# A change to a kernel

A Trainium2 kernel in raw Bass. Each change is traced through the code before it is run; then its result is given, and at the end why.

## The inputs

From the reference program:

~~~python
D_MODEL = 1024
BATCH = 1
SEQ = 1024
DEPTH = 1
GRID_W = 64
CTX_LEN = 256
RWKV_WIDTH = 512
RWKV_HEAD = 64
RWKV_HEADS = RWKV_WIDTH // RWKV_HEAD
DECAY_LORA = 32
AAA_LORA = 32
GATE_LORA = 96
DIFF_WIDTH = D_MODEL - RWKV_WIDTH
DIFF_HEAD = 64
DIFF_HEADS = DIFF_WIDTH // (2 * DIFF_HEAD)
D_FF = 2816
CONV_W = 3
Q_BLOCK = 128
ROPE_THETA = 10000.0
NORM_EPS = 1e-6
LN_X_EPS = 64e-5
SUBLN_EPS = 1e-5
ATTN_SCALE = DIFF_HEAD ** -0.5
RWKV_SPLITS = (RWKV_WIDTH, 2 * RWKV_WIDTH, 3 * RWKV_WIDTH,
               3 * RWKV_WIDTH + DECAY_LORA, 3 * RWKV_WIDTH + DECAY_LORA + AAA_LORA)
RWKV_COLS = 3 * RWKV_WIDTH + DECAY_LORA + AAA_LORA + GATE_LORA
DIFF_QK = DIFF_HEADS * 2 * DIFF_HEAD
DIFF_V = DIFF_HEADS * 2 * DIFF_HEAD
IN_COLS = RWKV_COLS + 2 * DIFF_QK + DIFF_V
N_META = 16
FOURIER_GROUPS = 4
FOURIER_GROUP_DIM = 128
FOURIER_WIDTH = FOURIER_GROUPS * FOURIER_GROUP_DIM
CONV_HEADS = 8
CONV_HEAD_DIM = 64
CONV_WIDTH = CONV_HEADS * CONV_HEAD_DIM
CONV_TAPS = 3
def setup_inputs(seed=0):
    out = dict(first_inputs(seed))
    for name, value in second_inputs(seed + 1).items():
        if name != "x":
            out[name + "_2"] = value
    return out
def setup_inputs(seed=0):
    import zlib
    import numpy as np
    out = dict(_drawn_inputs(seed))
    spreads = {}
    factors = {'w2_fwd': 5.618,
     'a0_fwd': 8.0,
     'w2_bwd': 6.193,
     'a0_bwd': 8.0,
     'ln_x_w': 11.568,
     'ln_x_b': 29.327,
     'lam_q2': 7.03,
     'subln_w': 8.343,
     'ffn_conv_b': 3.419,
     'b_gates_2': 8.0,
     'conv_b_mix_2': 8.0,
     'g_mix_post_2': 3.672,
     'g_ffn_pre_2': 3.297,
     'conv_b_ffn_2': 7.119,
     'g_ffn_post_2': 16.993,
     'r_k': 3.762,
     'lam_k1': 2.829}
    for name, (base, spread) in spreads.items():
        noise = np.random.default_rng([zlib.crc32(name.encode()), seed]).standard_normal(out[name].shape)
        drawn = base * np.exp(spread * noise) if base else spread * noise
        out[name] = jnp.asarray(drawn.astype(out[name].dtype))
    for name, factor in factors.items():
        out[name] = (out[name] * factor).astype(out[name].dtype)
    return out
~~~

## The kernel

This version passes the check below. Parts that the changes do not touch are left out, as marked.

~~~python
import math
from contextlib import ExitStack, contextmanager
import numpy as np
import concourse.bass as bass
from concourse import mybir
ALU = mybir.AluOpType
ACT = mybir.ActivationFunctionType
AX = mybir.AxisListType
F32 = mybir.dt.float32
F32R = mybir.dt.float32r
P = 128
D = 1024
KD = D // P
SEQ = 1024
CTX = 256
ALL = CTX + SEQ
# ... lines 17 to 24 left out
PAIRS = RW // P
HEADS = 4
RWKV_COLS = 1696
CH = 64
NB = 4
BT = CH * NB
GRID_W = 64
KEYT = ALL // P
EM = math.exp(-0.5)
class Kit:
    def sem(self, name):
# ... lines 36 to 41 stand in the diff
            yield block
        if self.taken:
            nc.clear_and_free_semaphores(self.taken)
            nc.all_engine_barrier()
        self.taken = []
# ... lines 47 to 70 left out
    at, col, placed = 0, {}, []
    for name, src, n in rows:
# ... lines 73 to 81 left out
    def at(name, cols, offset, dt=F32, parts=P):
        n = int(np.prod(cols))
        k.top = max(k.top, offset + 4 * n)
        return nc.alloc_sbuf_tensor_at(name, [parts] + list(cols), dt, offset=base + offset)
    k.at = at
# ... lines 87 to 108 left out
    k.xs = [at(f"xs{s}", [1296], 32768 + 5184 * s) for s in range(2)]
# ... lines 110 to 119 left out
    for kk in range(KD):
        last = nc.tensor.matmul(k.psum[0:2, bank, :], k.silu_c[:, kk, :], w[:, kk, :],
                                start=(kk == 0), stop=(kk == KD - 1))
# ... lines 123 to 125 left out
        last = nc.tensor.matmul(k.psum[:, bank, c0 + 2 * j:c0 + 2 * j + 2], row[0:2, j * P:(j + 1) * P],
                                k.ident[0:2, 0:2], start=True, stop=True)
# ... lines 128 to 130 left out
class Front:
# ... lines 132 to 134 left out
        sem, at = k.sem, k.at
        self.nc, self.k = nc, k
        ins = k.ins
# ... lines 138 to 167 left out
    def load_tile(self, sp, n):
        src, r, at = self.tiles[n]
# ... lines 170 to 173 left out
        sp.dma_start(self.rows[j][:, :], src[r:r + P, :]).then_inc(self.row_landed[j], 16)
# ... lines 175 to 178 left out
    def sync(self, sp, first_weights):
# ... lines 180 to 183 left out
        for name, src, n, at in self.early:
            sp.dma_start(self.stage[at:at + n, 0, :], src).then_inc(self.early_landed, 16)
# ... lines 186 to 192 left out
        sp.dma_start(*tiles_of(k.x_dram, k.xT[:, :, CTX:ALL])).then_inc(self.x_stored, 16)
        for dst, src in ((k.halves, k.ins["halves_k"]), (k.id64, k.ins["id64_k"])):
            sp.dma_start(dst[:, :], src).then_inc(self.tables, 16)
        sp.wait_ge(self.summed, 4)
    def gpsimd(self, pool):
# ... lines 198 to 203 left out
        for name, src, n, at in self.late:
            pool.dma_start(self.stage[at % P:at % P + n, at // P, :], src).then_inc(self.late_landed, 16)
# ... lines 206 to 213 left out
        for kk in range(KD):
# ... lines 215 to 272 left out
    def scalar_late(self, act):
        nc, k = self.nc, self.k
        act.wait_ge(self.mod_kept, 5)
        for kk in range(KD):
# ... lines 277 to 282 left out
            nc.scalar.activation(k.h_hi[:, kk, :], self.hat(kk, 0, ALL), ACT.Copy).then_inc(self.high, 1)
    def vector_early(self, dve):
# ... lines 285 to 308 left out
        for kk in range(KD):
            nc.vector.tensor_tensor(self.hat(kk, 0, ALL), k.xT[:, kk, :], acc(k, 0, ALL), ALU.mult).then_inc(self.hatted, 1)
# ... lines 311 to 324 left out
        for c0, c1, gain, shift in self.sides(kk):
# ... lines 326 to 332 left out
    def vector_late(self, dve):
        nc, k = self.nc, self.k
        self.shift(dve, 0)
        for kk in range(KD):
# ... lines 337 to 340 left out
        cols = self.k.n_batches * P
# ... lines 342 to 350 left out
STEPS = 5 * PAIRS
FIRST_STEP = 5
# ... lines 353 to 358 left out
def projection_memory(nc, k):
    low, high = 43136, 186496
    k.set = [k.at(f"step_set{s}", [4, 512], low + 8192 * s) for s in range(2)]
    k.bon = [k.at(f"bonus_part{s}", [512], low + 16384 + 2048 * s) for s in range(2)]
    k.kx = [k.at(f"k_in{s}", [ALL], low + 20480 + 5120 * s) for s in range(2)]
    k.rr = k.at("r_in", [ALL], low + 30720)
# ... lines 365 to 373 left out
    k.lo_tmp = k.at("lora_low", [ALL], low + 30720)
    k.cos, k.sin = k.at("rope_cos", [SEQ], high), k.at("rope_sin", [SEQ], high + 4096)
    k.qk_hi = k.at("qk_hi", [ALL], high + 8192, F32R)
    k.qk_lo = k.at("qk_lo", [ALL], high + 13312, F32R)
    k.sqk = [k.at(f"k_squares{c}", [512], (high + 18432, high + 20480, 14336)[c]) for c in range(3)]
    k.kkp = k.at("kk_part", [512], high + 22528)
# ... lines 380 to 388 stand in the diff
    every = [(0, 512), (512, 512), (1024, 256)]
    tokens_first = [(CTX, 512), (CTX + 512, 512), (0, CTX)]
# ... lines 391 to 397 stand in the diff
    z_done, z_kept, a_done, a_kept = (sem(f"in_{n}") for n in ("z_done", "z_kept", "a_done", "a_kept"))
    gate_done, gate_kept, gate_stored = sem("in_gate_done"), sem("in_gate_kept"), [sem(f"in_gate_stored{s}") for s in range(2)]
    sq_ready, sums_done, sums_kept = (sem(f"in_{n}") for n in ("sq_ready", "sums_done", "sums_kept"))
    rep_ready, norm_done, kk_ready = (sem(f"in_{n}") for n in ("rep_ready", "norm_done", "kk_ready"))
    factor_ready, cum_done, exps_done, prod_done = (sem(f"in_{n}") for n in ("factor_ready", "cum_done", "exps_done", "prod_done"))
# ... lines 403 to 416 stand in the diff
    ropes_upto = lambda n: sum(1 for m in range(n + 1) if roped(m))
    v_stores_upto = lambda n: 16 * sum(1 for m in range(n % 2, n + 1, 2) if kind(m) == "V")
    at_tile_of = {t: n for n, t in enumerate(IN_TILES)}
    step_dmas = lambda g: 16 * sum(2 if m % 5 == 0 else 1 for m in range(g % 2, g + 1, 2))
# ... lines 421 to 423 left out
    segments = ((0, CTX, 0), (CTX, SEQ, CTX + 1))
    dest = lambda n: {"g": k.kx[1], "l": k.vv, "k": k.kx[IN_TILES[n][1] % 2], "r": k.rr, "v": k.vv}[kind(n)]
    conv_row = lambda n: {"g": 0, "l": 12, "r": 0, "k": 4, "v": 8}[kind(n)] + IN_TILES[n][1]
    for_scalar, for_vector = k.psum[:, 6, :], k.psum[:, 7, :]
# ... lines 428 to 433 stand in the diff
            def weights(n):
                c = w_cols(n)
# ... lines 436 to 439 left out
                sp.dma_start(k.gate_dram[i // 2][:, (i % 2) * 512:(i % 2) * 512 + 512], k.bon[i % 2][:, :]).then_inc(gate_stored[i % 2], 16)
            def store_step(g):
# ... lines 442 to 448 stand in the diff
            def store_centred(p, c):
                c0, m = PARTS[c]
                sp.wait_ge(centred, 3 * p + c + 1)
                sp.dma_start(k.vc_dram[p][:, c0:c0 + m], k.vst[:, 0:m]).then_inc(centred_stored, 16)
            def store_tile(n):
                h, m = IN_TILES[n][1], width(n)
                if kind(n) == "V":
                    sp.wait_ge(acc_read, n + 1)
                    sp.dma_start(k.v_dram[h], k.xs[n % 2][:, 0:ALL]).then_inc(v_stored[n % 2], 16)
                elif roped(n):
                    to = k.q_dram if kind(n) == "q" else k.k_dram
# ... lines 460 to 471 stand in the diff
                    store_bonus(p, 1)
                if not is_conv(n):
# ... lines 474 to 481 left out
            for n in range(TOTAL + 1):
                if n + 2 < TOTAL:
                    sp.wait_ge(w_low, n + 2)
# ... lines 485 to 497 stand in the diff
            for d, name in enumerate(("fwd", "bwd")):
# ... lines 499 to 504 left out
        def _(pe):
            mm = nc.tensor.matmul
# ... lines 507 to 528 left out
            def learning(g):
# ... lines 530 to 534 left out
                last.then_inc(a_done, 1)
                asked["a"] += 1
            def gate(i):
                p, half = divmod(i, 2)
                scalar_bank_free()
                if i == 0:
                    pe.wait_ge(consts, 1)
# ... lines 542 to 564 left out
            def mean(p, c):
# ... lines 566 to 568 left out
                mm(for_vector[:, 0:m], k.halves[:, :], k.vv[:, c0:c0 + m], start=True, stop=True).then_inc(mean_done, 1)
                asked["mean"] += 1
            def bonus(p, c):
                vector_bank_free()
                pe.wait_ge(bonus_in, 2 * p + c)
                mm(for_vector[:, :], k.halves[:, :], k.bon[c - 1][:, :], start=True, stop=True).then_inc(bonus_done, 1)
# ... lines 575 to 608 left out
            for n in range(1, TOTAL):
# ... lines 610 to 613 left out
                if n >= 2:
                    pe.wait_ge(acc_read, n - 1)
# ... lines 616 to 628 left out
        def _(act):
# ... lines 630 to 634 left out
            def xs_free(n):
# ... lines 636 to 638 left out
                if n >= 2 and kind(n - 2) == "V":
                    act.wait_ge(v_stored[n % 2], v_stores_upto(n - 2))
            def take_tile(n):
# ... lines 642 to 648 stand in the diff
                elif roped(n):
                    for j in range(4):
                        last = nc.scalar.activation(k.xs[s][quarters[j ^ 1], 0:SEQ], tokens(s)[quarters[j], :], ACT.Copy)
                    if kind(n) == "K":
                        act.wait_ge(worked, worked_upto(n - 1))
                        if kind(n - 1) == "V":
                            act.wait_ge(v_stored[(n - 1) % 2], v_stores_upto(n - 1))
                        last = nc.scalar.activation(k.xs[1 - s][:, SEQ:ALL], k.psum[:, 3 * s + 2, 0:CTX], ACT.Copy)
                    last.then_inc(turned, 1)
                else:
                    nc.scalar.activation(k.xs[s][:, 0:SEQ], tokens(s), ACT.Copy)
                    nc.scalar.activation(k.xs[s][:, SEQ:ALL], k.psum[:, 3 * s + 2, 0:CTX], ACT.Copy).then_inc(acc_read, 1)
            def rope_high(n):
                i = ropes_upto(n)
                act.wait_ge(rotated, i)
                if i > 1:
                    act.wait_ge(qk_stored, 32 * (i - 1))
                nc.scalar.activation(k.qk_hi[:, 0:width(n)], k.xs[1 - n % 2][:, 0:width(n)], ACT.Copy,
                                     scale=-0.125 if kind(n) == "q" else 1.0).then_inc(high, 1)
            def keep_rates(g):
                p, _, subs = step_subs(g)
                if g >= 2:
                    act.wait_ge(step_stored[g % 2], step_dmas(g - 2))
# ... lines 672 to 676 left out
            def keep_learning(g):
                p, c, subs = step_subs(g)
                act.wait_ge(a_done, g + 1)
# ... lines 680 to 684 left out
                if c and subs[0][0] == 0:
                    if p:
                        act.wait_ge(bonus_stored[c - 1], 16 * p)
# ... lines 688 to 726 left out
            for n in range(TOTAL):
# ... lines 728 to 732 left out
                if n == 0:
# ... lines 734 to 737 left out
                    nc.scalar.activation(k.kx[1][:, CTX:ALL], k.kx[1][:, CTX:ALL], ACT.Sigmoid).then_inc(gate_in, 1)
# ... lines 739 to 767 left out
        def _(dve):
            tt, stt = nc.vector.tensor_tensor, nc.vector.scalar_tensor_tensor
            def weight_low(n):
                dve.wait_ge(w_high, n + 1)
                tt(k.w_lo[:, n % 2, :], k.w_raw[:, 0, :], k.w_hi[:, n % 2, :].bitcast(F32), ALU.subtract).then_inc(w_low, 1)
            def repeat(p, c):
# ... lines 774 to 779 left out
                nc.vector.tensor_copy(k.rep[:, 0:m].rearrange("p (a b) -> p a b", b=CH),
                                      inv.unsqueeze(2).to_broadcast([P, m // CH, CH])).then_inc(rep_ready, 1)
# ... lines 782 to 805 left out
            def products(g):
                p, c, subs = step_subs(g)
                s = k.set[g % 2]
                kx, rr, kk = k.kx[p % 2], k.rr, k.kkp
# ... lines 810 to 827 left out
                if both:
                    tt(t, t, rr[:, c0:c0 + m], ALU.mult).then_inc(bonus_in, 1)
                dve.drain()
                for d, c0, m, o in subs:
                    q, dec = s[:, 2, o:o + m], s[:, 3, o:o + m]
                    if d == 0:
                        tt(q[:, 1:m], kk[:, 1:m], dec[:, 0:m - 1], ALU.mult)
                    else:
                        tt(q[:, 0:m - 1], kk[:, 0:m - 1], dec[:, 1:m], ALU.mult)
# ... lines 837 to 844 stand in the diff
                dve.wait_ge(bonus_done, 2 * p + c)
                stt(out=k.bon[c - 1][:, :], in0=for_vector[:, :], scalar=0.5, in1=k.vv[:, c0:c0 + m],
                    op0=ALU.mult, op1=ALU.mult).then_inc(bonus_kept, 1)
            def centre(p, c):
                c0, m = PARTS[c]
                dve.wait_ge(mean_done, 3 * p + c + 1)
                if 3 * p + c:
                    dve.wait_ge(centred_stored, 16 * (3 * p + c))
                stt(out=k.vst[:, 0:m], in0=for_vector[:, 0:m], scalar=-1.0 / CH, in1=k.vv[:, c0:c0 + m],
                    op0=ALU.mult, op1=ALU.add).then_inc(centred, 1)
            def conv(n):
# ... lines 856 to 859 left out
                dve.wait_ge(acc_read, n + 1)
                for c in (0, 1 + CTX, 2 + ALL):
                    nc.vector.memset(k.xs[s][:, c:c + 1], 0.0)
                if IN_TILES[n] == ("r", 0):
# ... lines 864 to 874 stand in the diff
                dve.drain()
            def rotate(n):
                s, i = n % 2, ropes_upto(n)
                turn, rot = k.xs[s][:, 0:SEQ], k.xs[1 - s][:, 0:SEQ]
                if i == 1:
                    dve.wait_ge(tables, 32)
                if kind(n - 1) == "V":
                    dve.wait_ge(v_stored[1 - s], v_stores_upto(n - 1))
# ... lines 883 to 885 left out
                tt(rot, tokens(s), k.cos[:, :], ALU.mult).then_inc(acc_read, 1)
                dve.drain()
                tt(rot, rot, turn, ALU.add).then_inc(rotated, 1)
# ... lines 889 to 902 left out
            nc.vector.memset(k.keep[:, 0:512:CH], 0.0).then_inc(consts, 1)
            for n in range(TOTAL):
# ... lines 905 to 938 left out
                if n == 3:
                    dve.wait_ge(lora_high, 1)
                    tt(k.lo_tmp[0:32, :], k.vv[0:32, :], k.lz[0:32, :].bitcast(F32), ALU.subtract)
                    tt(k.lo_tmp[32:64, :], k.vv[32:64, :], k.la[32:64, :].bitcast(F32), ALU.subtract).then_inc(lora_low, 1)
# ... lines 943 to 956 left out
    ins = k.ins
# ... lines 958 to 964 left out
class Direction:
    def __init__(self, u, kb, qv, m1, e, tt, x, w1, yg, h):
        self.u, self.kb, self.qv = u, kb, qv
        self.m1, self.e = m1, e
        self.tt, self.x = tt, x
        self.w1 = w1
        self.yg, self.h = yg, h
MOD_LATER = 32
MOD_COLS = 1024
def rwkv_memory(nc, k):
    k.ym_at = 180032
# ... lines 976 to 998 stand in the diff
    k.dir = [half(d) for d in range(2)]
    assert o[0] <= k.ym_at, o[0]
def head_sums(nc, k, bank, src, c0, tiles):
    for t in range(tiles):
        last = nc.tensor.matmul(k.psum[:, bank, 2 * t:2 * t + 2], src[:, c0 + t * P:c0 + (t + 1) * P],
# ... lines 1004 to 1006 left out
def rwkv(nc, k):
    rwkv_memory(nc, k)
    sem = k.sem
    U = CH * 4
    Q = 5
    sides = lambda e: slice(64 * e, 64 * e + 64)
    chunks = lambda x: x.rearrange("p (c n) -> p c n", c=NB)
    start_col = lambda q, d: 0 if q == 0 else (q * BT if d == 0 else (Q - q) * BT)
    G = Q * PAIRS
    pair = lambda g: divmod(g, Q)
    y_index = lambda g: (Q - 1) * (g // Q) + g % Q - 1
    chunk = lambda j, d: j if d == 0 else NB - 1 - j
    level_bank = [k.psum[:, d, :] for d in range(2)]
    h_bank = [k.psum[:, 2 + d, :] for d in range(2)]
    y_bank = k.psum[:, 4, :]
    pool_bank = lambda n: k.psum[:, 5 + n % 3, :]
    n_of = lambda q, item: ITEMS * q + item
    mod_cols = 16 * P
# ... lines 1025 to 1033 stand in the diff
    mod_added, mod_done = sem("scan_mod_added"), sem("scan_mod_done")
    cleared = sem("scan_cleared")
# ... lines 1036 to 1044 left out
    with k.stage(nc) as block:
        @block.sync
        def _(sp):
            def unit(g):
                p, q = pair(g)
# ... lines 1050 to 1066 stand in the diff
            for g in range(3, G):
                for d in range(2):
                    sp.wait_ge(g_kept[d], g - 2)
                unit(g)
# ... lines 1071 to 1081 left out
        def _(pool):
            for i in range(4 * KD):
# ... lines 1084 to 1087 left out
                pool.dma_start(k.mod_w[i % 3][:, :], w_mod[:, kk, c:c + MOD_COLS]).then_inc(mod_landed[i % 3], 16)
        @block.tensor
        def _(pe):
            mm = nc.tensor.matmul
# ... lines 1092 to 1113 left out
            def wide(q, d, e):
                s, v = k.dir[d], sides(e)
                u = s.u[q % 3]
                n = n_of(q, 4 * d + 2 + e)
                out = pool_bank(n)
# ... lines 1119 to 1126 stand in the diff
                n = n_of(q, 8 + d)
                out = pool_bank(n)
# ... lines 1129 to 1131 left out
                for c in range(NB):
# ... lines 1133 to 1163 left out
            def solve(q, d):
# ... lines 1165 to 1167 left out
                for c in range(NB):
                    for h in range(2):
                        u, e = sides(h), 1 - h
                        last = mm(b[u, c * P:(c + 1) * P], s.tt[u, 1 + q % 2, c, :], s.e[q % 2][u, c, 2 + e:5:2 - e, :],
                                  start=True, stop=True)
                last.then_inc(w_done[d], 1)
            def gather(q, d):
                s, b = k.dir[d], level_bank[d]
                pe.wait_ge(w_kept[d], q + 1)
# ... lines 1177 to 1183 stand in the diff
            def own(q, d):
                s, m1, turned = k.dir[d], k.dir[d].m1[q % 2], k.dir[d].e[q % 2]
                pe.wait_ge(w_kept[d], q + 1)
                if q:
                    pe.wait_ge(h_kept[d], NB * q)
                for j in range(NB):
# ... lines 1190 to 1204 left out
            def chain(q, j):
                for d in range(2):
# ... lines 1207 to 1211 left out
                    if q or j:
                        pe.wait_ge(h_kept[d], NB * q + j)
# ... lines 1214 to 1285 left out
            for half in range(2):
                scales(PAIRS - 1, half, level_bank[half])
        @block.vector
        def _(dve):
            def keep_wide(q, d, e):
                n = n_of(q, 4 * d + 2 + e)
# ... lines 1292 to 1300 stand in the diff
                dve.drain()
                for e in range(2):
                    u = sides(1 - e)
                    nc.vector.tensor_tensor(s.tt[u, 1 + q % 2], s.m1[q % 2][u, :, e, 0:CH],
                                            k.maskl[d][u, 0, :].unsqueeze(1).to_broadcast([64, NB, CH]), ALU.mult)
            def add_eye(q, d):
                s = k.dir[d]
# ... lines 1308 to 1310 left out
            def turn_first(q, d):
                s = k.dir[d]
                dve.drain()
                nc.vector.transpose(s.tt[:, 0].rearrange("p c n -> p (c n)"),
                                    s.tt[:, 1 + q % 2].rearrange("p c n -> p (c n)")).then_inc(t_ready[d], 1)
# ... lines 1316 to 1320 left out
            def update(q, d, level):
# ... lines 1322 to 1324 left out
                nc.vector.tensor_tensor(new, new, level_bank[d][:, BT:2 * BT], ALU.subtract).then_inc(u_kept[d], 1)
                if level < 4:
                    dve.drain()
                    nc.vector.transpose(flat[:, 1 + q % 2], new).then_inc(t_turned[d], 1)
            def keep_g(q, d):
# ... lines 1330 to 1336 stand in the diff
            def mod_add(i):
                b, kk = divmod(i, KD)
                out = k.mod_sum[:, b * MOD_COLS:(b + 1) * MOD_COLS]
                dve.wait_ge(mod_landed[i % 3], 16 * (i // 3) + 16)
                if kk == 0:
                    nc.vector.tensor_scalar(out, k.mod_w[i % 3][:, :], k.silu_c[:, kk, 0:1], None,
# ... lines 1343 to 1354 left out
            def repeat_inverse(f):
# ... lines 1356 to 1358 left out
                nc.vector.tensor_copy(k.spread[:, :].rearrange("p (a b) -> p a b", b=CH),
                                      stat[:, 32:48].unsqueeze(2).to_broadcast([P, 16, CH])).then_inc(fin_rep, 1)
# ... lines 1361 to 1373 left out
            nc.vector.memset(k.zero[:, :], 0.0).then_inc(cleared, 1)
            dve.wait_ge(consts, 64)
# ... lines 1376 to 1433 left out
        def _(act):
            def keep_late(q, d, e):
                n = n_of(q, 4 * d + e)
                act.wait_ge(late_done, 4 * q + 2 * d + e + 1)
                if q > 1 and e == 0:
                    act.wait_ge(h_done[d], NB * (q - 2) + 1)
# ... lines 1440 to 1442 left out
            def keep_start(q, d):
                s, out = k.dir[d], pool_bank(n_of(q, 8 + d))
                act.wait_ge(s_done, 2 * q + d + 1)
                nc.scalar.activation(s.e[q % 2][:, :, 4, :], chunks(out[:, 0:BT]), ACT.Copy).then_inc(s_kept, 1)
# ... lines 1447 to 1455 left out
            def keep_h(q, j):
                p, part = pair(q)
                for d in range(2):
                    c = chunk(j, d)
                    end = start_col(part, d) // CH + c
                    act.wait_ge(h_done[d], NB * q + j + 1)
                    nc.scalar.activation(k.dir[d].h[:, (j + 1) % NB, :], h_bank[d][:, j * CH:(j + 1) * CH], ACT.Copy,
                                         scale=k.dec[:, p, d, end:end + 1]).then_inc(h_kept[d], 1)
                if j == NB - 1 and part:
# ... lines 1465 to 1467 left out
                    for d in range(2):
                        y = (k.ym[:, p, :], k.yb)[d]
                        nc.scalar.activation(y[:, start_col(part, d) - CTX:start_col(part, d) - CTX + BT],
                                             y_bank[:, d * BT:(d + 1) * BT], ACT.Copy).then_inc(y_kept, 1)
# ... lines 1472 to 1477 left out
            def stage_unit(q, d):
                s = k.dir[d]
                u, kb, qv = s.u[q % 3], s.kb[q % 2], s.qv[q % 2]
                twice = lambda x: chunks(x).unsqueeze(2).to_broadcast([P, NB, 2, CH])
                act.wait_ge(landed[d][q % 3], 32 * (q // 3 + 1))
# ... lines 1483 to 1487 left out
                nc.scalar.activation(qv[:, :, 1, :], chunks(u[:, 2, :]), ACT.Copy).then_inc(staged[d], 1)
# ... lines 1489 to 1532 left out
    def at(name, cols, dt=F32):
        t = k.at(name, cols, o[0], dt)
        o[0] += (4 * int(np.prod(cols)) + 31) // 32 * 32
        return t
# ... lines 1537 to 1567 left out
def attention(nc, k):
    sem = k.sem
    ins = k.ins
# ... lines 1571 to 1585 left out
    with k.stage(nc) as block:
# ... lines 1587 to 1737 left out
        def _(dve):
# ... lines 1739 to 1798 left out
            for b in range(TILES // 4):
                n = slice(4 * b, 4 * b + 4)
                nc.vector.tensor_tensor(k.osb[:, n, :], k.osb[:, n, :],
                                        k.rms[:, 2, n].unsqueeze(2).to_broadcast([P, 4, P]), ALU.mult).then_inc(o_scaled, 1)
# ... lines 1803 to 1822 left out
PART = 256
# ... lines 1824 to 1828 left out
        self.w_low, self.acc_done, self.acc_read, self.worked = w_low, acc_done, acc_read, worked
class Down:
    def __init__(self, nc, k, name, w, split_at, gain_post, x_dram, x_at, first_slot):
        sem = k.sem
        self.nc, self.k, self.w, self.gain_post = nc, k, w.rearrange("(k p) n -> p k n", p=P), gain_post
        self.x_dram, self.x_at = x_dram, x_at
        self.landed = [sem(f"{name}_w_landed{s}") for s in range(3)]
# ... lines 1836 to 1849 left out
        at = [split_at, split_at + 2048] + [146432 + 2048 * j for j in range(4)] + [32768 + 2048 * j for j in range(3)]
        pair = [[k.at(f"{name}_g{part}{j}", [PART], a + 1024 * q, F32R) for q, part in enumerate(("hi", "lo"))]
# ... lines 1852 to 1855 left out
    def cols(self, p):
# ... lines 1857 to 1886 left out
    def load(self, sp, i):
# ... lines 1888 to 1893 left out
        sp.dma_start(self.raw[self.slot(i)], self.weight(i)).then_inc(self.landed[self.slot(i)], 16)
    def high(self, act, i):
        s, w = self.slot(i), self.depth(i) * P
        act.wait_ge(self.landed[s], 16 * self.nth(i))
# ... lines 1898 to 1910 left out
        last = self.nc.vector.tensor_tensor(self.lo[s][:, 0:w], self.raw[s][:, 0:w], self.hi[s][:, 0:w].bitcast(F32),
                                            ALU.subtract)
# ... lines 1913 to 2006 left out
        at = self.x_at + p * PART
        pool.dma_start(self.row(p, "x", kk % 4), self.x_dram[kk][:, at:at + PART]).then_inc(self.x_landed[kk % 4], 16)
    def tensor_step(self, pe, i):
# ... lines 2010 to 2012 left out
        if i == 0:
            pe.wait_ge(self.up.acc_read, self.up.jobs - 1)
        elif n == 0:
            if p == 1:
                pe.wait_ge(self.up.acc_read, self.up.jobs)
# ... lines 2018 to 2070 left out
class DownToMerge(Down):
# ... lines 2072 to 2076 left out
    def __init__(self, nc, k, name, w, split_at, gain_post, x_dram, x_at, first_slot):
        super().__init__(nc, k, name, w, split_at, gain_post, x_dram, x_at, first_slot)
        sem = k.sem
# ... lines 2080 to 2083 left out
        self.meta = {n: sem(f"{name}_meta_{n}") for n in ("landed", "turned", "kept", "squared", "summed", "meaned",
# ... lines 2085 to 2095 left out
        at = k.at
# ... lines 2097 to 2114 left out
        self.c_in, self.prod = at("gate_c", [PAD2], T), at("c_times_v", [PAD2 + 2], T + 4192)
# ... lines 2116 to 2132 left out
        kind, m = self.job(i - DOWN_STEPS)
        if kind in ("fourier", "conv"):
            return (self.w_fourier if kind == "fourier" else self.w_conv)[:, :, m * P:(m + 1) * P]
        FW = 512
        at = {"u": 0, "U": 0, "c": FW, "b": 2 * FW, "v": 3 * FW, "gate0": 4 * FW, "gate1": 4 * FW + D}[kind] + m * P
        return self.w_in[:, :, at:at + P]
    def load(self, sp, i):
# ... lines 2140 to 2143 left out
        sp.dma_start(self.raw[s][:, 0:kt * P].rearrange("p (k n) -> p k n", n=P),
                     self.weight(i)).then_inc(self.landed[s], 16)
# ... lines 2146 to 2388 left out
    def pieces(self, kind):
# ... lines 2390 to 2596 left out
        self.stored = [k.sem(f"{name}_stored{s}") for s in range(2)]
        self.stored_end = k.sem(f"{name}_stored_from_sync")
        self.x_last, self.x_turned, self.x_kept = (k.sem(f"{name}_last_x_{n}") for n in ("landed", "turned", "kept"))
# ... lines 2600 to 2603 left out
    last = SEQ // PART - 1
# ... lines 2605 to 2650 left out
        for kk in range(KD):
# ... lines 2652 to 2675 left out
        for kk in range(4 * half, 4 * half + 4):
# ... lines 2677 to 2717 left out
        at = p * PART + t * P
# ... lines 2719 to 2795 left out
def mixer_out_to_ffn(nc, k, name, spec):
    sem = k.sem
    hs, y, a_hi, a_lo, h_hi, h_lo = spec["halves"], spec["y"], spec["a_hi"], spec["a_lo"], spec["h_hi"], spec["h_lo"]
    x_dram, before, after = spec["x_dram"], spec.get("before"), spec["after"]
# ... lines 2800 to 2808 left out
    UNITS = 2 * KD
# ... lines 2810 to 2812 left out
    STEPS = UNITS + len(jobs)
    unit = lambda i: (i // KD, i % KD)
# ... lines 2815 to 2824 left out
    w_high, w_low, acc_done, acc_read = (sem(f"{name}_{n}") for n in ("w_high", "w_low", "acc_done", "acc_read"))
# ... lines 2826 to 2833 left out
    after.up = Up(STEPS, len(jobs), w_low, acc_done, acc_read, worked)
# ... lines 2835 to 2845 left out
    def sync(sp):
        for i in range(STEPS):
# ... lines 2848 to 2851 left out
            if i < UNITS:
                src = w_out[:, :, unit(i)[1] * P:unit(i)[1] * P + P]
            else:
                c = col(job(i)[0])
                src = w_up[:, :, c:c + P]
# ... lines 2857 to 3145 left out
    ins = k.ins
    col = lambda n: k.prm[:, k.col[n]:k.col[n] + KD]
    ffn_memory(nc, k)
    at, half = k.at, SEQ // 2
# ... lines 3150 to 3203 left out
    ins = k.ins
    at, n0, n1 = k.at, 460, L2 - 460
# ... lines 3206 to 3229 left out
def program(nc, ins, out):
    k = Kit()
    k.ins = ins
    with ExitStack() as ctx:
        k.nc, k.taken = nc, []
# ... lines 3235 to 3238 left out
        k.op_dram = nc.dram_tensor("rw_operands", [PAIRS, 2, P, 4, ALL], F32, kind="Internal").ap()
        k.vc_dram = nc.dram_tensor("rw_values", [PAIRS, P, ALL], F32, kind="Internal").ap()
# ... lines 3241 to 3292 left out
def kernel(**inputs):
# ... lines 3294 to 3296 left out
    arrays, ins = {}, {}
# ... lines 3298 to 3300 left out
        ins[name] = nc.dram_tensor(f"in_{name}", a.shape, mybir.dt.from_np(a.dtype), kind="ExternalInput").ap()
    out = nc.dram_tensor("out", (1, SEQ, D), F32, kind="ExternalOutput").ap()
    program(nc, ins, out)
    got = run_bass_kernel_spmd(nc, [arrays], core_ids=[0])
    return got.results[0]["out"]
~~~

## The check

Each version is built for the chip and then run in the instruction-level simulator with its race detector on. The run must end, and the outputs must be finite and agree with the reference within bounds. A version can fail by a data race, a semaphore race, a deadlock, NaN or inf, wrong values, a read of memory that it has not written, or a refusal by the build. The simulator fills memory that was never written with NaN and refuses most reads of bytes that still belong to an earlier tile. The race detector takes semaphore waits and drains, with what follows from them, as order. Queue order serves between TensorE's matmuls and transposes, except in the row-tile case below; on another engine it does not order a compute instruction's write after an earlier compute instruction's read, whatever the distance. It also counts as data races, when nothing orders them, two engines on one PSUM bank and 32-partition quadrant, reads included; two matmuls from different row tiles of one tiling mode into one bank and quadrant; and two Pool instructions in which different Q7 cores both read or both write the same 16 partitions, the cores being counted from each operand's start partition. A wait on an engine's compute instruction covers its earlier compute instructions. Most reads of SBUF or PSUM bytes last written under another tensor's name are refused, padding included.

## Change 1, to the kernel above

~~~diff
--- before.py
+++ after.py
@@ -36,6 +36,8 @@
         s = self.nc.alloc_semaphore(name)
         self.taken.append(s)
         return s
+    def carried(self, name):
+        return self.nc.alloc_semaphore(name)
     @contextmanager
     def stage(self, nc):
         with nc.Block() as block:
@@ -380,9 +382,18 @@
     k.dec = k.at("chunk_decay", [PAIRS, 2, ALL // CH], high + 24576)
     k.omk = k.at("one_minus_k_a", [PAIRS], high + 25216)
     k.rep = k.at("inverse_norms", [512], 12288)
+def first_unit_memory(nc, k):
+    o = k.unit_at = 84096
+    k.unit_first = [k.at(f"unit_first_{d}", [5, BT], o + 20 * BT * d) for d in range(2)]
+    o += 40 * BT
+    k.mask = [k.at(f"mask{d}", [2, P], o + 8 * P * d) for d in range(2)]
+    o += 16 * P
+    k.maskl = [k.at(f"mask_levels{d}", [6, CH], o + 24 * CH * d) for d in range(2)]
+    k.unit_end = o + 48 * CH
 def in_projection(nc, k):
     front = Front(nc, k)
     projection_memory(nc, k)
+    first_unit_memory(nc, k)
     sem = k.sem
     TOTAL = len(IN_TILES)
     w_in = k.ins["w_in"][0].rearrange("(k p) n -> p k n", p=P)
@@ -391,7 +402,9 @@
     w_landed, w_high, w_low = sem("in_w_landed"), sem("in_w_high"), sem("in_w_low")
     acc_done, acc_read, worked = sem("in_acc_done"), sem("in_acc_read"), sem("in_worked")
     tables, turned, rotated, high = (sem(f"in_{n}") for n in ("tables", "turned", "rotated", "high"))
-    qk_stored, v_stored = sem("in_qk_stored"), [sem(f"in_v_stored{s}") for s in range(2)]
+    qk_stored, v_stored = k.carried("in_qk_stored"), [k.carried(f"in_v_stored{s}") for s in range(2)]
+    k.unit_landed = [k.carried(f"scan_unit_landed{d}_0") for d in range(2)]
+    k.consts_landed = k.carried("scan_consts_landed")
     raw_landed, g2_landed, consts = sem("in_raw_landed"), sem("in_g2_landed"), sem("in_consts")
     lw_high, lw_low = sem("in_lora_w_high"), sem("in_lora_w_low")
     lora_high, lora_low, lora_ready, gate_in = (sem(f"in_{n}") for n in ("lora_high", "lora_low", "lora_ready", "gate_in"))
@@ -403,14 +416,16 @@
     step_stored = [sem(f"in_step_stored{s}") for s in range(2)]
     mean_done, centred, centred_stored = (sem(f"in_{n}") for n in ("mean_done", "centred", "centred_stored"))
     bonus_in, bonus_done, bonus_kept = (sem(f"in_{n}") for n in ("bonus_in", "bonus_done", "bonus_kept"))
-    bonus_stored = [sem(f"in_bonus_stored{s}") for s in range(2)]
+    bonus_stored = [k.carried(f"in_bonus_stored{s}") for s in range(2)]
     kind = lambda n: IN_TILES[n][0]
     roped = lambda n: kind(n) in "qK"
     is_conv = lambda n: kind(n) in "glkrv"
     first_col = {"g": 1568, "l": 1536, "r": 0, "k": RW, "v": 2 * RW, "q": RWKV_COLS, "K": RWKV_COLS + RW,
                  "V": RWKV_COLS + 2 * RW}
     w_cols = lambda n: first_col[kind(n)] + P * IN_TILES[n][1]
-    pieces = lambda n: every if is_conv(n) else tokens_first[0:2] if kind(n) == "q" else tokens_first
+    no_ctx = lambda n: kind(n) in "gr"
+    pieces = lambda n: tokens_first[0:2] if kind(n) in "grq" else every if is_conv(n) else tokens_first
+    segments_of = lambda n: segments[1:] if no_ctx(n) else segments
     width = lambda n: SEQ if kind(n) == "q" else ALL
     tokens = lambda s: k.psum[:, 3 * s:3 * s + 2, :].rearrange("p a b -> p (a b)")
     worked_upto = lambda n: sum(1 for m in range(n + 1) if kind(m) != "V")
@@ -428,6 +443,9 @@
     stat = k.stat[:, :, :].rearrange("p a b -> p (a b)")
     prm = lambda n, p: rows_of(k, n, p)
     pair_step = lambda n: divmod(n - FIRST_STEP, 5)
+    k.late_stores = [(qk_stored, 32 * ropes_upto(TOTAL - 1))]
+    for s in range(2):
+        k.late_stores += [(v_stored[s], v_stores_upto(TOTAL - 2 + s)), (bonus_stored[s], 16 * PAIRS)]
     with k.stage(nc) as block:
         @block.sync
         def _(sp):
@@ -442,7 +460,9 @@
                 p, c, subs = step_subs(g)
                 sp.wait_ge(prod_done, g + 1)
                 for d, c0, m, o in subs:
-                    sp.dma_start(k.op_dram[p, d][:, :, c0:c0 + m], k.set[g % 2][:, :, o:o + m]).then_inc(step_stored[g % 2], 16)
+                    planes = 4 if c else 3
+                    sp.dma_start(k.op_dram[p, d][:, 0:planes, c0:c0 + m],
+                                 k.set[g % 2][:, 0:planes, o:o + m]).then_inc(step_stored[g % 2], 16)
             def store_bonus(p, c):
                 sp.wait_ge(bonus_kept, 2 * p + c)
                 sp.dma_start(k.bonus_dram[p][:, (c - 1) * 512:c * 512], k.bon[c - 1][:, :]).then_inc(bonus_stored[c - 1], 16)
@@ -460,12 +480,24 @@
                     sp.wait_ge(worked, worked_upto(n))
                     sp.dma_start(to[0, h], k.qk_hi[:, 0:m].bitcast(F32)).then_inc(qk_stored, 16)
                     sp.dma_start(to[1, h], k.qk_lo[:, 0:m].bitcast(F32)).then_inc(qk_stored, 16)
+            def first_unit():
+                sp.wait_ge(a_done, STEPS)
+                sp.wait_ge(step_stored[0], step_dmas(0))
+                sp.wait_ge(centred_stored, 16)
+                for d in range(2):
+                    sp.dma_start(k.unit_first[d][:, 0:4, :], k.op_dram[0, d][:, :, 0:BT]).then_inc(k.unit_landed[d], 16)
+                    sp.dma_start(k.unit_first[d][:, 4, :], k.vc_dram[0][:, 0:BT]).then_inc(k.unit_landed[d], 16)
+                for d in range(2):
+                    sp.dma_start(k.mask[d][:, :, :], k.ins["mask_k"][d]).then_inc(k.consts_landed, 16)
+                    sp.dma_start(k.maskl[d][:, :, :], k.ins["levels_k"][d]).then_inc(k.consts_landed, 16)
             def stores(n):
                 p, s = pair_step(n)
                 for i in gates_first.get(n, ()) + gates_later.get(n, ()):
                     store_gate(i)
                 if 0 <= n - FIRST_STEP < STEPS:
                     store_step(n - FIRST_STEP)
+                if n - FIRST_STEP == STEPS - 1:
+                    first_unit()
                 if p >= 1 and s == 0:
                     store_bonus(p - 1, 2)
                 if 0 <= p < PAIRS and s == 3:
@@ -485,13 +517,10 @@
                     weights(n + 2)
                 if n >= 1:
                     stores(n - 1)
-            sp.wait_ge(qk_stored, 32 * ropes_upto(TOTAL - 1))
             sp.wait_ge(centred_stored, 16 * 3 * PAIRS)
             for s in range(2):
-                sp.wait_ge(v_stored[s], v_stores_upto(TOTAL - 2 + s))
                 sp.wait_ge(gate_stored[s], 16 * PAIRS)
                 sp.wait_ge(step_stored[s], step_dmas(STEPS - 2 + s))
-                sp.wait_ge(bonus_stored[s], 16 * PAIRS)
         @block.gpsimd
         def _(pool):
             front.gpsimd(pool)
@@ -642,7 +671,9 @@
                 s = n % 2
                 xs_free(n)
                 act.wait_ge(acc_done, n + 1)
-                if is_conv(n):
+                if no_ctx(n):
+                    nc.scalar.activation(k.xs[s][:, 2 + CTX:2 + ALL], tokens(s), ACT.Copy).then_inc(acc_read, 1)
+                elif is_conv(n):
                     nc.scalar.activation(k.xs[s][:, 1:1 + CTX], acc(k, s, CTX), ACT.Copy)
                     nc.scalar.activation(k.xs[s][:, 2 + CTX:2 + ALL], acc(k, s, ALL)[:, CTX:ALL],
                                          ACT.Copy).then_inc(acc_read, 1)
@@ -837,8 +868,9 @@
                 dve.drain()
                 for d, c0, m, o in subs:
                     e = 0 if d == 0 else CH - 1
-                    nc.vector.tensor_copy(s[:, 2, o + e:o + m:CH], kk[:, e:m:CH])
-                    last = tt(s[:, 3, o:o + m], rr[:, c0:c0 + m], s[:, 3, o:o + m], ALU.mult)
+                    last = nc.vector.tensor_copy(s[:, 2, o + e:o + m:CH], kk[:, e:m:CH])
+                    if c:
+                        last = tt(s[:, 3, o:o + m], rr[:, c0:c0 + m], s[:, 3, o:o + m], ALU.mult)
                 last.then_inc(prod_done, 1)
             def keep_bonus(p, c):
                 c0, m = PARTS[c]
@@ -864,11 +896,11 @@
                     dve.wait_ge(lora_ready, 1)
                 if IN_TILES[n] == ("k", 1):
                     dve.wait_ge(gate_done, 2 * PAIRS)
-                for c, m, x in segments:
+                for c, m, x in segments_of(n):
                     nc.vector.tensor_scalar(u[:, c:c + m], k.xs[s][:, x + 1:x + 1 + m], tap[1], None, ALU.mult)
                 for j in (0, 2):
                     dve.drain()
-                    for c, m, x in segments:
+                    for c, m, x in segments_of(n):
                         last = stt(out=u[:, c:c + m], in0=k.xs[s][:, x + j:x + j + m], scalar=tap[j], in1=u[:, c:c + m],
                                    op0=ALU.mult, op1=ALU.add)
                 last.then_inc(worked, 1)
@@ -976,23 +1008,25 @@
     attention_memory(nc, k)
     o = [k.loaded_first]
     def at(name, cols, dt=F32):
+        n = (4 * int(np.prod(cols)) + 31) // 32 * 32
+        if o[0] < k.unit_end and o[0] + n > k.unit_at:
+            o[0] = k.unit_end
         t = k.at(name, cols, o[0], dt)
-        o[0] += (4 * int(np.prod(cols)) + 31) // 32 * 32
+        o[0] += n
         return t
     k.ym = k.at("mixed", [KD, SEQ], k.ym_at)
-    k.mask = [at(f"mask{d}", [2, P]) for d in range(2)]
-    k.maskl = [at(f"mask_levels{d}", [6, CH]) for d in range(2)]
-    k.zero = at("zero", [CH])
     later = k.ym_at + 4 * PAIRS * SEQ
     k.yb, k.bonus_in, k.gate_in = (k.at(n, [SEQ], later + 4096 * j) for j, n in enumerate(("y_backward", "bonus_in", "gate_in")))
+    k.mod_sum = at("mod_sum", [MOD_LATER * P])
+    k.mod_w = [at(f"mod_w{s}", [MOD_COLS]) for s in range(3)]
     k.ysq = at("y_squares", [SEQ])
     k.spread = k.ysq
-    k.mod_sum = at("mod_sum", [MOD_LATER * P])
-    k.mod_w = [at(f"mod_w{s}", [MOD_COLS]) for s in range(3)]
+    units = [[k.unit_first[d]] + [at(f"unit_{d}_{u}", [5, BT]) for u in (1, 2)] for d in range(2)]
+    k.zero = at("zero", [CH])
     def half(d):
         def many(n, cols, count=2):
             return [at(f"{n}_{d}_{u}", cols) for u in range(count)]
-        return Direction(u=many("unit", [5, BT], 3), kb=many("kb", [NB, 3, CH]),
+        return Direction(u=units[d], kb=many("kb", [NB, 3, CH]),
                          qv=many("qv", [NB, 3, CH]), m1=many("m1", [NB, 2, P]), e=many("turned", [NB, 5, CH]),
                          yg=many("yg", [2, NB, CH]), tt=at(f"tt_{d}", [3, NB, CH]), x=k.at(f"x_{d}", [NB, CH], later + 12288 + 1024 * d),
                          h=at(f"h_{d}", [NB, CH]), w1=at(f"w1_{d}", [NB, CH]))
@@ -1025,9 +1059,10 @@
     w_mod = k.ins["w_mod"][0].rearrange("(k p) n -> p k n", p=P)
     stat = k.stat[:, :, :].rearrange("p a b -> p (a b)")
     two = lambda name: [sem(f"scan_{name}{d}") for d in range(2)]
-    landed = [[sem(f"scan_unit_landed{d}_{b}") for b in range(3)] for d in range(2)]
+    landed = [[k.unit_landed[d]] + [sem(f"scan_unit_landed{d}_{b}") for b in (1, 2)] for d in range(2)]
     staged = two("staged")
-    consts = sem("scan_consts_landed")
+    consts = k.consts_landed
+    k.taken += k.unit_landed + [consts] + [s for s, _ in k.late_stores]
     extras_landed = sem("scan_bonus_gate_landed")
     head_landed = sem("scan_first_head_landed")
     mod_landed = [sem(f"scan_mod_landed{s}") for s in range(3)]
@@ -1050,17 +1085,16 @@
                 for d in range(2):
                     cols = slice(start_col(q, d), start_col(q, d) + BT)
                     u, src, got = k.dir[d].u[g % 3], k.op_dram[p, d], landed[d][g % 3]
-                    sp.dma_start(u[:, 0:4, :], src[:, :, cols]).then_inc(got, 16)
+                    planes = 4 if q else 3
+                    sp.dma_start(u[:, 0:planes, :], src[:, 0:planes, cols]).then_inc(got, 16)
                     sp.dma_start(u[:, 4, :], k.vc_dram[p][:, cols]).then_inc(got, 16)
             def extras(p):
                 if p:
                     sp.wait_ge(fin_out, p)
                 sp.dma_start(k.bonus_in[:, :], k.bonus_dram[p]).then_inc(extras_landed, 16)
                 sp.dma_start(k.gate_in[:, :], k.gate_dram[p]).then_inc(extras_landed, 16)
-            unit(0)
-            for d in range(2):
-                sp.dma_start(k.mask[d][:, :, :], k.ins["mask_k"][d]).then_inc(consts, 16)
-                sp.dma_start(k.maskl[d][:, :, :], k.ins["levels_k"][d]).then_inc(consts, 16)
+            for stored, count in k.late_stores:
+                sp.wait_ge(stored, count)
             unit(1)
             unit(2)
             extras(0)
@@ -1119,8 +1153,10 @@
                 pool_free(n)
                 for c in range(NB):
                     cols = slice(c * CH, (c + 1) * CH)
-                    last = mm(out[:, c * P:(c + 1) * P], s.kb[q % 2][v, c, e:e + 2, :].rearrange("p a n -> p (a n)"),
-                              u[v, 2:4, cols], start=True, stop=True)
+                    right = u[v, 2:4, cols] if pair(q)[1] else u[v, 2, cols]
+                    w = P if pair(q)[1] else CH
+                    last = mm(out[:, c * P:c * P + w], s.kb[q % 2][v, c, e:e + 2, :].rearrange("p a n -> p (a n)"),
+                              right, start=True, stop=True)
                 last.then_inc(wide_done, 1)
             def start(q, d):
                 s = k.dir[d]
@@ -1177,7 +1213,8 @@
                 for c in range(NB):
                     for e in range(2):
                         v, u = sides(e), sides(1 - e)
-                        mm(b[v, c * CH:(c + 1) * CH], s.w1[u, c, :], s.m1[q % 2][u, c, e, CH:P], start=True, stop=True)
+                        if pair(q)[1]:
+                            mm(b[v, c * CH:(c + 1) * CH], s.w1[u, c, :], s.m1[q % 2][u, c, e, CH:P], start=True, stop=True)
                         last = mm(b[v, BT + c * CH:BT + (c + 1) * CH], s.w1[u, c, :], s.e[q % 2][u, c, e, :],
                                   start=True, stop=True)
                 last.then_inc(g_done[d], 1)
@@ -1292,9 +1329,10 @@
                 dve.wait_ge(wide_done, 4 * q + 2 * d + e + 1)
                 if q > 1 and e == 0:
                     dve.wait_ge(h_done[d], NB * (q - 2) + 1)
-                nc.vector.tensor_tensor(k.dir[d].m1[q % 2][:, :, e, :],
-                                        pool_bank(n).rearrange("p (c n) -> p c n", c=NB),
-                                        k.mask[d][:, e, :].unsqueeze(1).to_broadcast([P, NB, P]),
+                w = P if pair(q)[1] else CH
+                nc.vector.tensor_tensor(k.dir[d].m1[q % 2][:, :, e, 0:w],
+                                        pool_bank(n).rearrange("p (c n) -> p c n", c=NB)[:, :, 0:w],
+                                        k.mask[d][:, e, 0:w].unsqueeze(1).to_broadcast([P, NB, w]),
                                         ALU.mult).then_inc(wide_kept, 1)
             def first_blocks(q, d):
                 s = k.dir[d]
@@ -1330,7 +1368,8 @@
                 s = k.dir[d]
                 yg = s.yg[q % 2]
                 dve.wait_ge(g_done[d], q + 1)
-                nc.vector.tensor_tensor(yg[:, 0], chunks(level_bank[d][:, 0:BT]), chunks(s.u[q % 3][:, 3, :]), ALU.add)
+                if pair(q)[1]:
+                    nc.vector.tensor_tensor(yg[:, 0], chunks(level_bank[d][:, 0:BT]), chunks(s.u[q % 3][:, 3, :]), ALU.add)
                 nc.vector.tensor_tensor(yg[:, 1], chunks(level_bank[d][:, BT:2 * BT]),
                                         k.id64[:, :].unsqueeze(1).to_broadcast([P, NB, CH]),
                                         ALU.add).then_inc(g_kept[d], 1)
~~~

### Trace

**Step 1. Hunks in order.**
- Kit: `carried` allocates a semaphore without adding it to `taken`.
- New `first_unit_memory`: unit_first[0..1], mask, maskl, from byte 84096.
- Front stage: calls it; qk_stored, v_stored and bonus_stored become carried; adds unit_landed and consts_landed.
- `no_ctx`, `pieces`, `segments_of`: g and r tiles compute tokens only.
- `late_stores`: a list of semaphores and counts.
- `store_step`: 3 planes at c = 0, otherwise 4.
- New `first_unit` on SP, called after the last step's store; end-of-stage waits on qk, v and bonus are removed.
- `take_tile`: a token-only copy for g and r.
- `products`: plane 3 is multiplied by rr only when c is nonzero.
- `conv`: token segment only for g and r.
- `rwkv_memory`: `at` skips the reserved region, and the order changes.
- Scan: landed and consts reuse carried semaphores; `unit` loads 3 planes at q = 0; unit(0) is removed and the late waits are added.
- `wide`, `gather`, `keep_wide`, `keep_g`: half width, or no y part, when the part is 0.

**Step 2. The reserved bytes.** BT = 64 * 4 = 256. One unit_first takes 5 * 256 * 4 = 5120 bytes, and 20 * BT = 5120 matches. Two take 10240, reaching 94336. The masks take 2 * 1024, reaching 96384. The mask levels take 2 * 1536, reaching 99456, and `o + 48 * CH` = 96384 + 3072 agrees. `k.rr` spans 73856 to 78976. What sits at 84096 during projection is in left-out lines; `sp.wait_ge(a_done, STEPS)` is the printed guard for it.

**Step 3. Token-only r and g tiles.** Pieces are (256,512) and (768,512), the layout q already uses in `tokens(s)`. The scalar engine copies to xs columns 258 to 1281. `conv` still clears columns 0, 257 and 1282. Segment (256, 1024, 257) reads xs from 257 to 1282, so both edges are zeros and the rest was just written. The gate's sigmoid takes `CTX:ALL` only. For r at c = 0, the printed consumer is now inside `if c:`. The bonus product under `if both` pairs with `bonus_in` at 2p + c for c = 1, 2, although the definition of `both` is left out. No printed read of rr[:, 0:256] remains.

**Step 4. `products` at c = 0.** Both directions end in `tensor_copy`, and the last one carries `prod_done`. The increment is on a vector instruction, so waiting on it covers the earlier ones. Plane 3 of the set then holds the bare decay, and `store_step` does not send it.

**Step 5. What DRAM holds after `store_step`.** `step_dmas` counts two DMAs when m % 5 == 0, so c = 0 is the context step with both directions. For g = 0 each DMA writes `k.op_dram[p, d][:, 0:planes, c0:c0 + m]` with planes = 3 and columns 0:256. Steps with c nonzero write all four planes of token columns, 512 at a time per direction. For g = 5, 10 and 15 the context columns again get three planes. Plane 3, columns 0:256 of every `op_dram[p, d]` therefore has no writer after this change. `rw_operands` is an Internal tensor, so the host does not fill it either. `store_step` was the printed writer of these bytes.

**Step 6. Who reads plane 3 there?** In the scan, `unit(g)` at q = 0 uses `planes = 4 if q else 3` for g = 5, 10 and 15, which stays inside written bytes. For g = 0 the load is in `first_unit`: `sp.dma_start(k.unit_first[d][:, 0:4, :], k.op_dram[0, d][:, :, 0:BT])`. The source is `[:, :, 0:BT]`, all four planes, columns 0:256. Per partition, 256 of its 1024 fp32 values were never written, and this happens for d = 0 and d = 1. Could a later line fill them before the load? No: only `store_step` writes op_dram, and none of its 20 calls covers plane 3 below column 256. The DMA reads unwritten memory on every schedule.

**Step 7. Does the value matter downstream?** `wide` takes `u[v, 2, cols]` at part 0 and `keep_g` skips `s.u[q % 3][:, 3, :]`. The printed compute lines leave plane 3 alone, so NaN need not reach an output. The read itself is still made by the DMA, and the check counts a read of memory not written as a failure.

**Step 8. Ordering of `first_unit`.** It needs step_stored[0] ≥ 32. Could later even steps supply the count? Steps 0, 2 and 4 share this semaphore. `keep_rates(g)` waits for `step_dmas(g - 2)` before set g is filled, so by the time step 19 is stored the first two DMAs have landed in full. For centred_stored ≥ 16, `centre` waits 16 * (3p + c) before each next one, so its stores go one at a time. The Trainium skill's page "DMA: Bandwidth & Descriptors" warns against counts shared by DMAs in flight; these chains close that for the waited bytes.

**Step 9. Carried stores.** Removed waits: qk_stored, v_stored and bonus_stored at the end of the stage. They return on SP in the scan before unit(1), with the same counts, and these semaphores join `k.taken` there. bonus_in at 200512 and gate_in at 204608 are loaded after those waits. Pool's first mod_w loads do not wait for them. Whether they meet xs (32768 to 43136) or bon (59520 to 63616) depends on `loaded_first`, which is left out. The total below 180032 cannot be formed either.

**Step 10. Narrow scan work at part 0.** `wide` writes 64 columns at c * 128, and `keep_wide` reads exactly `[:, :, 0:w]` with w = 64. `solve` uses tt and e. `first_blocks` uses m1 columns 0:CH, which are written. `gather` skips the y half and `keep_g` skips its reader. The part-0 reads in `own` and `chain` are partly left out.

**Step 11. Weighing.** The certain fault is the four-plane load in `first_unit` against the three-plane context store. It is reached at the end of the projection stage, before the scan's possible overlaps. The forecast is a refused read of never-written DRAM; NaN is the alternative name for the same bytes.

Verdict before the run: it reads memory that it has not written, or goes out of bounds (chance of passing: 9 in 100).

### Result

The version produced NaN or inf.

~~~text
NonfiniteError: rw_operands has 32768 nan elements, 25%
~~~

## Trying a fix

Step 6 found it: one direction's load from `rw_operands` in `first_unit` takes 128 * 4 * 256 = 131072 elements, and the unwritten plane 3 is 128 * 256 = 32768 of them, the message's 25%. The load must be cut to the three stored planes.

~~~diff
--- before.py
+++ after.py
@@ -486,5 +486,5 @@
                 sp.wait_ge(centred_stored, 16)
                 for d in range(2):
-                    sp.dma_start(k.unit_first[d][:, 0:4, :], k.op_dram[0, d][:, :, 0:BT]).then_inc(k.unit_landed[d], 16)
+                    sp.dma_start(k.unit_first[d][:, 0:3, :], k.op_dram[0, d][:, 0:3, 0:BT]).then_inc(k.unit_landed[d], 16)
                     sp.dma_start(k.unit_first[d][:, 4, :], k.vc_dram[0][:, 0:BT]).then_inc(k.unit_landed[d], 16)
                 for d in range(2):
~~~

The load now matches `unit`, which takes three planes for units 5, 10 and 15, so every source byte has been stored. `unit_landed` still rises by 32 per direction. Plane 3 of `unit_first` stays unwritten in SBUF, so a left-out reader at part 0 in `stage_unit`, `own` or `chain` would fail next. The overlap of early scan tiles with stores still in flight also depends on left-out addresses. Both risks look smaller than the cured fault. Chance of passing: 85 in 100.

The patched version passed the check.

The run confirms that the three-plane load passes (the patched version was not run on a chip). It bears out no separate hunk. The patch cures the fault: the read of unstored elements is gone, and no order is added. It gives up nothing of the change, since the early load of the first unit and the three-plane context stores both stay. The forecast's left-out reader of plane 3 and left-out addresses were stated as risks, and no fault showed there.

## Why change 1 failed

The deciding rule comes from the check's text and the message: never-written memory holds NaN, and the source of a DMA is tested even where nothing computes on the copy.

Before the change, `store_step` sent all four planes of the context columns, so the full-plane load in `unit` met only stored bytes.

By the code, a chip would copy stale DRAM into unused SBUF and compute the same result (not run). Only the checker objects.

The trace in hindsight. The trace found the right fault; the form of the report was not as forecast. Steps 5 and 6 decided it.

Step 11 missed only the form of the report in "a refused read of never-written DRAM": the check reported nan elements in `rw_operands`, which the same step had named as the alternative for the same bytes. Step 7 said "NaN need not reach an output"; that holds, and the source of the load alone raised the error.

The patched version's pass shows, for the simulator, no fault behind the doubts of steps 2, 9 and 10, which rested on left-out lines: the contents at 84096, `loaded_first`, and the part-0 reads in `own` and `chain`.

To carry over. When a change stops storing part of a DRAM tensor, compare the slice of every load of it, newly added prefetches included, with the slices still stored. In this check, a load of unwritten elements fails even if no compute instruction uses them.
